# A change to a kernel

A Trainium2 kernel in raw Bass. Each change is traced through the code before it is run; then its result is given, and at the end why.

## The inputs

From the reference program:

~~~python
D_MODEL = 2048
BATCH = 1
SEQ = 256
DEPTH = 1
CHUNK = 64
EPS = 1e-6
N_MOD = 9
D_FF = 5632
SSD_D_INNER = 2048
SSD_HEAD_DIM = 64
SSD_HEADS = SSD_D_INNER // SSD_HEAD_DIM
SSD_GROUPS = 8
SSD_STATE = 128
SSD_CONV = 4
SSD_XBC = SSD_D_INNER + 2 * SSD_GROUPS * SSD_STATE
ATT_HEADS = 16
ATT_KV_HEADS = 4
ATT_HEAD_DIM = 128
ATT_WIDTH = ATT_HEADS * ATT_HEAD_DIM
ATT_KV_WIDTH = ATT_KV_HEADS * ATT_HEAD_DIM
IDX_HEADS = 16
IDX_HEAD_DIM = 64
TOPK_MAX = 256
Q_BLOCK = 128
ALIBI_MAX_BIAS = 8.0
N_BRANCH = 2
IN_SPLITS = (SSD_D_INNER, SSD_XBC, SSD_HEADS, ATT_WIDTH, ATT_KV_WIDTH, ATT_KV_WIDTH,
             IDX_HEADS * IDX_HEAD_DIM, IDX_HEAD_DIM, IDX_HEADS, N_BRANCH * D_MODEL)
D_IN_PROJ = sum(IN_SPLITS)
kernel_name = 'hybrid_ssd_dsa_macaron_block'
~~~

The reference program's inputs, by name, type and shape:

~~~text
x: float32 [1, 256, 2048]
c: float32 [1, 2048]
positions: int32 [1, 256]
w_ada: float32 [1, 2048, 18432]
b_ada: float32 [1, 18432]
norm_ffn1: float32 [1, 2048]
ffn1_w1: float32 [1, 2048, 5632]
ffn1_w3: float32 [1, 2048, 5632]
ffn1_w2: float32 [1, 5632, 2048]
norm_mix: float32 [1, 2048]
w_in: float32 [1, 2048, 14448]
ssd_conv_w: float32 [1, 4, 4096]
ssd_conv_b: float32 [1, 4096]
ssd_dt_bias: float32 [1, 32]
ssd_a_log: float32 [1, 32]
ssd_d: float32 [1, 32]
ssd_norm: float32 [1, 2048]
q_norm: float32 [1, 128]
k_norm: float32 [1, 128]
w_br_ssd: float32 [1, 2048, 2048]
w_br_att: float32 [1, 2048, 2048]
w_out: float32 [1, 2048, 2048]
norm_ffn2: float32 [1, 2048]
ffn2_w1: float32 [1, 2048, 5632]
ffn2_w3: float32 [1, 2048, 5632]
ffn2_w2: float32 [1, 5632, 2048]
~~~

## The kernel

This version passes the check below. Parts that the changes do not touch are left out, as marked.

~~~python
from contextlib import ExitStack
import numpy as np
import concourse.bass as bass
from concourse import mybir
F32 = mybir.dt.float32
F32R = mybir.dt.float32r
I32 = mybir.dt.int32
ALU = mybir.AluOpType
ACT = mybir.ActivationFunctionType
AX = mybir.AxisListType
P = 128
T = 256
HALF = T // P
D = 2048
KT = D // P
FF = 5632
NB = 512
FBLK = FF // NB
QB = D // NB
UNIT = 2 * NB
UPB = KT // 2
RAW = 4
SPLIT = 4
# ... lines 24 to 30 left out
ADA_FIRST = 4
# ... lines 32 to 47 left out
HD = 128
# ... lines 49 to 53 left out
class At:
    def __init__(self, n0, per=0, trip=0):
        self.n0, self.per, self.trip = n0, per, trip
    def __add__(self, k):
        return At(self.n0 + k, self.per, self.trip)
    def slot(self, ring):
        assert self.per % ring == 0
        return self.n0 % ring
    def count(self, each=1, plus=0):
        n = self.n0 // each + plus
        if self.per == 0:
            return n
        assert self.per % each == 0
        return self.trip * (self.per // each) + n
def build(nc, x, c, positions, w_ada, b_ada, norm_ffn1, ffn1_w1, ffn1_w3, ffn1_w2, norm_mix, w_in,
# ... lines 69 to 73 left out
    def place(name, offset, shape, dt=F32):
        return nc.alloc_sbuf_tensor_at(name, [P, *shape], dt, offset=origin + offset)
# ... lines 76 to 79 left out
    KB = 1024
    raw = place("raw", region(RAW * UNIT * 4), [RAW, UNIT])
    w_hi = place("w_hi", region(SPLIT * UNIT * 4), [SPLIT, UNIT], F32R)
    w_lo = place("w_lo", region(SPLIT * UNIT * 4), [SPLIT, UNIT], F32R)
    xT_hi = place("xT_hi", region(KT * T * 4), [KT, T], F32R)
    xT_lo = place("xT_lo", region(KT * T * 4), [KT, T], F32R)
    xT_raw = place("xT_raw", base[0] - KT * T * 4, [KT, T])
    at_h = region(16 * KB)
    h = place("h", at_h, [HALF, D])
    at_y = region(16 * KB)
    y = place("y", at_y, [HALF, D])
    vecT = place("vecT", region(114 * 4), [114])
    convT = place("convT", region(128 * 4), [128])
    badaT = place("badaT", region(144 * 4), [144])
    modT = place("modT", region(144 * 4), [144])
    cact = place("cact", region(KT * 4), [KT])
# ... lines 96 to 98 left out
    scale_col = place("scale_col", region(KT * 4), [KT])
# ... lines 100 to 104 left out
    key_pos = place("key_pos", region(T * 4), [T])
    key_chunk = place("key_chunk", region(T * 4), [T])
    query_pos = place("query_pos", region(8), [HALF])
    query_chunk = place("query_chunk", region(8), [HALF])
# ... lines 109 to 120 left out
    q_scale = place("q_scale", region(4), [1])
# ... lines 122 to 129 left out
    row_sum = place("row_sum", region(16), [2, HALF])
    row_inv = place("row_inv", region(16), [2, HALF])
    at_temp = base[0]
    ada_raw = place("ada_raw", at_temp, [ADA_RING, ADA_COLS])
    ada_acc = place("ada_acc", at_temp + 16 * KB, [ADA_COLS])
    silu_a = place("silu_a", at_temp + 20 * KB, [HALF, NB])
    act_tok = place("act_tok", at_temp + 24 * KB, [HALF, NB])
    aT_hi = place("aT_hi", at_temp + 28 * KB, [4, T], F32R)
# ... lines 138 to 143 stand in the diff
    pos_col = place("pos_col", at_temp + 39 * KB, [HALF], I32)
    xs = place("xs", at_temp + 20 * KB, [GROUPS, HALF, T])
    ki_tok = place("ki_tok", at_temp + 20 * KB, [HALF, 2, 64])
    zs = place("zs", at_temp + 36 * KB, [GROUPS, HALF, T])
    yT_hi = place("yT_hi", at_temp + 20 * KB, [KT, T], F32R)
    yT_lo = place("yT_lo", at_temp + 36 * KB, [KT, T], F32R)
    bT = place("bT", at_temp + 52 * KB, [GROUPS, T])
    cT = place("cT", at_temp + 60 * KB, [GROUPS, T])
    qiT = place("qiT", at_temp + 68 * KB, [IDX_H // 2, T])
    oT_hi = place("oT_hi", at_temp + 52 * KB, [KT, T], F32R)
    oT_lo = place("oT_lo", at_temp + 68 * KB, [KT, T], F32R)
    PADW = T + 4
    padded = place("padded", at_y, [2, 4, PADW])
    conv = place("conv", at_y + 9 * KB, [4, T])
    decay = place("decay", at_y, [3, 4, P])
    cb = place("cb", at_y + 6 * KB, [3, P])
    xdt = place("xdt", at_y + 8 * KB, [HALF, 4, 64])
    yg = place("yg", at_y + 10 * KB, [HALF, T])
    yg2 = place("yg2", at_y + 12 * KB, [HALF, T])
    qT = place("qT", at_y, [4, T])
    probs = place("probs", at_y + 4 * KB, [2, HALF, T])
    pT = place("pT", at_y + 8 * KB, [2, 2, T])
    sg0 = place("sg0", at_h, [HALF, NB])
    sg1 = place("sg1", at_h + 4 * KB, [HALF, NB])
    kT = place("kT", at_h + 8 * KB, [KVH, T])
    vt = place("vt", at_h + 12 * KB, [HALF, NB])
    qn = place("qn", at_temp, [HALF, NB])
    sq = place("sq", at_temp + 4 * KB, [HALF, NB])
    dist = place("dist", at_temp + 8 * KB, [HALF, T])
    score = place("score", at_temp + 10 * KB, [HALF, T])
    banned = place("banned", at_temp + 12 * KB, [HALF, T])
    rel = place("rel", at_temp + 14 * KB, [2, HALF, T])
    mT_hi = place("mT_hi", at_temp, [4, T], F32R)
    mT_lo = place("mT_lo", at_temp + 4 * KB, [4, T], F32R)
    h_dram = nc.dram_tensor("h_spill", (P, HALF, D), F32).ap()
    psum = ctx.enter_context(nc.psum_tensor("psum", [P, 8, NB], F32))
    def sem(name):
        return ctx.enter_context(nc.semaphore(name))
    raw_in = [sem(f"raw_in{k}") for k in range(RAW)]
    hi_ready = sem("hi_ready")
    split_ready = sem("split_ready")
    unit_done = sem("unit_done")
    ada_in = [sem(f"ada_in{k}") for k in range(ADA_RING)]
    ada_used = sem("ada_used")
# ... lines 188 to 193 stand in the diff
    cols_ready = sem("cols_ready")
    cact_ready = sem("cact_ready")
    squares = sem("squares")
    sums_ready = sem("sums_ready")
    staged = sem("staged")
    row_ready = sem("row_ready")
    mean_ready = sem("mean_ready")
    rstd_ready = sem("rstd_ready")
    xn_ready = sem("xn_ready")
    scale_ready = sem("scale_ready")
    xn_turned = sem("xn_turned")
# ... lines 205 to 213 left out
    y_zero = sem("y_zero")
# ... lines 215 to 219 left out
    pos_in = sem("pos_in")
    pos_ready = sem("pos_ready")
    q_scale_ready = sem("q_scale_ready")
    h_spilled = sem("h_spilled")
    h_loaded = sem("h_loaded")
    pads = sem("pads")
# ... lines 226 to 277 left out
    FFN_UNITS = FBLK * 3 * UPB
# ... lines 279 to 283 left out
    MIX = FFN_UNITS
    FRONT = MIX + UPB
    start = [MIX] + [FRONT + 3 + UPB * b for b in range(NW - 1)]
# ... lines 287 to 290 left out
    MEND = M1 + (QB - 1) * MBODY
# ... lines 292 to 297 left out
    ada_left = N_ADA - (ADA_FIRST + FBLK)
    ffn_base = [0, MEND + UPB]
# ... lines 300 to 305 left out
    mod_cols = lambda chunk: slice(chunk * KT, (chunk + 1) * KT)
    def rows_cols(w, row, cols):
        return w[row:row + 2 * P, cols].rearrange("(k p) n -> p k n", p=P)
    def ffn_sources(f, first, trip):
        w1, w3, w2 = ffn_w[f]
        if first:
# ... lines 312 to 347 left out
    def _(sp):
        def load_unit(n, source):
            s = n.slot(RAW)
            if n.n0 >= RAW:
                sp.wait_ge(split_ready, n.count(plus=1 - RAW))
            sp.dma_start(as2(raw[:, s, :]), source).then_inc(raw_in[s], 16)
        def load_ada(m, source):
            s = m.slot(ADA_RING)
            if m.n0 >= ADA_RING:
                sp.wait_ge(ada_used, m.count(plus=1 - ADA_RING))
            sp.dma_start(ada_raw[:, s, :], source).then_inc(ada_in[s], 16)
        for e in range(ADA_FIRST):
            for k in range(KT):
                load_ada(At(e * KT + k), ada_source(0, e, k))
# ... lines 362 to 367 stand in the diff
                if f or u >= RAW:
                    load_unit(At(n + u), source)
                if f == 0:
                    load_ada(At(ADA_FIRST * KT + u), ada_source(0, ADA_FIRST, u))
            with sp.Fori(0, FBLK - 1) as trip:
                for u, source in enumerate(ffn_sources(f, False, trip)):
                    load_unit(At(n + FIRST + u, BODY, trip), source)
                    if f == 0 and u < KT:
                        load_ada(At((ADA_FIRST + 1) * KT + u, KT, trip), ada_source(trip, ADA_FIRST + 1, u))
            for u, source in enumerate(ffn_w2_sources(ffn_w[f][2][(FBLK - 1) * NB:, :])):
                load_unit(At(n + FFN_UNITS - UPB + u), source)
            if f == 1:
                break
            mix_ada = (ADA_FIRST + FBLK) * KT
            for n in range(MIX, M0):
                if n in FRONT_SIZE:
                    s = At(n).slot(RAW)
                    k, w = FRONT_SIZE[n]
                    sp.wait_ge(split_ready, n + 1 - RAW)
                    sp.dma_start(raw[:, s, 0:k * w].rearrange("p (k n) -> p k n", k=k), mix_source(n)).then_inc(raw_in[s], 16)
                    continue
                load_unit(At(n), mix_source(n))
                if n < start[at_block["qi"]] and (n - (MIX if n < FRONT else FRONT + 3)) % 2:
                    load_ada(At(mix_ada), ada_source(0, mix_ada // KT, mix_ada % KT))
# ... lines 392 to 394 left out
            with sp.Fori(0, QB - 1) as trip:
# ... lines 396 to 399 left out
        for q in range(QB):
            cols = slice(q * NB, (q + 1) * NB)
            sp.wait_ge(h_ready, 2 * QB + q + 1)
            sp.dma_start(out[0].rearrange("(s p) d -> p s d", p=P)[:, :, cols], h[:, :, cols]).then_inc(stored, 16)
        sp.wait_ge(stored, 16 * QB)
    @block.gpsimd
    def _(pool):
        nc.gpsimd.memset(ident[:], 0.0).then_inc(consts, 1)
        nc.gpsimd.memset(upper[:], 1.0).then_inc(consts, 1)
        nc.gpsimd.memset(ones[:], 1.0).then_inc(consts, 1)
        nc.gpsimd.memset(mhalf[:], -0.5).then_inc(consts, 1)
        pool.wait_ge(consts, 4)
        nc.gpsimd.affine_select(out=ident[:], in_=ident[:], compare_op=ALU.not_equal, fill=1.0, base=0,
                                pattern=[[1, P]], channel_multiplier=-1).then_inc(consts, 1)
        nc.gpsimd.affine_select(out=upper[:], in_=upper[:], compare_op=ALU.is_ge, fill=0.0, base=0,
                                pattern=[[1, P]], channel_multiplier=-1).then_inc(consts, 1)
        means = [0]
        def inverse_root(dst, mid, src, size, signal):
            nc.gpsimd.tensor_scalar(mid, src, 1.0 / size, EPS, ALU.mult, ALU.add).then_inc(mean_ready, 1)
            means[0] += 1
            pool.wait_ge(mean_ready, means[0])
            nc.gpsimd.tensor_tensor(dst, mid, mhalf[:, 0:src.shape[-1]], ALU.pow).then_inc(signal, 1)
        def norm(f):
# ... lines 423 to 429 stand in the diff
                    pool.wait_ge(y_squares, g + 1)
                    inverse_root(y_rstd[:], y_base[:], y_sum[:], T, y_rstd_ready)
            for i, b in enumerate([at_block["k"]] + [at_block["q"] + j for j in range(4)]):
                if n == end[b] + 3:
# ... lines 434 to 444 stand in the diff
            rows(vecs[row:row + count, :], v[0].rearrange("(r n) -> r n", n=P))
            row += count
        rows(convs[:], ssd_conv_w[0].rearrange("j (r n) -> (j r) n", n=P))
        rows(badas[:, 0, :], b_ada[0][0:P * P].rearrange("(r n) -> r n", n=P))
        rows(badas[0:16, 1, :], b_ada[0][P * P:].rearrange("(r n) -> r n", n=P))
        def spread(dst, src):
            act.dma_start(dst, src.rearrange("(o n) -> o n", o=1).broadcast_to((P, src.shape[0]))).then_inc(pos_in, 16)
        spread(dt_bias[:], ssd_dt_bias[0])
        spread(a_exp[:], ssd_a_log[0])
        spread(skip[:], ssd_d[0])
# ... lines 455 to 461 stand in the diff
                done[0] += 1
        def cast(n):
            act.wait_ge(raw_in[n.slot(RAW)], n.count(each=RAW, plus=1) * 16)
            if n.n0 >= SPLIT:
                act.wait_ge(unit_done, n.count(plus=1 - SPLIT))
            size = UNIT
# ... lines 468 to 477 stand in the diff
                ins = nc.scalar.activation(y[:, half, cols], h[:, half, cols], ACT.Square,
                                           accum_out=ssum[:, half, q:q + 1])
            ins.then_inc(squares, 1)
        def stage(f, j):
            act.wait_ge(xn_turned, UPB * f + j + 1)
            bank = turn_bank(f, j)
            if f == 0:
                ins = nc.scalar.activation(xT_raw[:, 2 * j:2 * j + 2, :], psum[:, bank, :].rearrange("p (k t) -> p k t", k=2), ACT.Copy)
# ... lines 486 to 489 left out
            ins.then_inc(staged, 1)
        def norm_first():
            act.wait_ge(x_in, 16)
# ... lines 493 to 495 left out
            for half in range(HALF):
                nc.scalar.activation(y[:, half, :], h[:, half, :], ACT.Copy, scale=rstd[:, half:half + 1]).then_inc(xn_ready, 1)
            for j in range(UPB):
                stage(0, j)
            cast_units(SPLIT)
        def turn_tail(f, n):
            for q in range(QB):
                cast_units(n + 2 * q + 5)
# ... lines 504 to 510 left out
                cast_units(n + 2 * q + 6)
                stage(f, 2 * q + 1)
        def norm(f):
            for j in range(UPB):
                act.wait_ge(xm_ready, UPB * f + j + 1)
                if f == 0:
                    ins = nc.scalar.activation(xT_hi[:, 2 * j:2 * j + 2, :], norm_tmp[:, j % 2], ACT.Copy)
                else:
                    for k in range(2):
                        col = mod_cols((0, 3, 6)[f]).start + 2 * j + k
# ... lines 521 to 526 stand in the diff
                ins = nc.scalar.activation(silu_a[:, s, :], psum[:, s, :], ACT.Silu)
            ins.then_inc(silu_ready, 1)
        def act_hi(o):
            act.wait_ge(act_turned, o.count(plus=1))
            for j in range(2):
                ins = nc.scalar.activation(aT_hi[:, 2 * j:2 * j + 2, :], psum[:, 4 + j, :].rearrange("p (k t) -> p k t", k=2), ACT.Copy)
            ins.then_inc(ahi_ready, 1)
        def ffn(f):
            n0 = ffn_base[f]
            o0 = f * FBLK
            cast_units(n0 + UPB + LAG)
            act.wait_ge(unit_done, n0 + UPB)
            silu(At(o0))
            cast_units(n0 + FIRST)
# ... lines 541 to 548 left out
            done[0] = n0 + FFN_UNITS - UPB
            cast_units(n0 + FFN_UNITS - UPB + LAG)
            act_hi(At(o0 + FBLK - 1))
            if f == 0:
                turn_tail(1, n0 + FFN_UNITS - UPB)
            cast_units(n0 + FFN_UNITS + (SPLIT if f == 0 else 0))
        def pair(b):
            return 2 * (b % 2)
        def conv_in(b):
            act.wait_ge(unit_done, end[b])
            act.wait_ge(pads, 1)
# ... lines 560 to 565 left out
            for j in range(2):
                src = psum[:, pair(b) + j, :].rearrange("p (k t) -> p k t", k=2)
                nc.scalar.activation(padded[:, b % 2, 2 * j:2 * j + 2, 3:3 + T], src, ACT.Copy)
            channel = {"xs": 0, "b": 16, "c": 24}[kind[b]] + 4 * WBLOCKS[b][1]
            for k in range(4):
                ins = nc.scalar.activation(conv[:, k, :], psum[:, pair(b) + k // 2, (k % 2) * T:(k % 2 + 1) * T],
                                           ACT.Identity, scale=convT[:, 96 + channel + k:97 + channel + k],
                                           bias=vecT[:, 80 + channel + k:81 + channel + k])
            ins.then_inc(pair_read[b % 2], 1)
        def conv_silu(b):
# ... lines 576 to 578 left out
            first = 0 if kind[b] == "xs" else 4 * i
            nc.scalar.activation(dst[:, first:first + 4, :], conv[:], ACT.Silu).then_inc(conv_out, 1)
# ... lines 581 to 588 left out
        def z_out(b):
            i = WBLOCKS[b][1]
            act.wait_ge(unit_done, end[b])
            for half in range(HALF):
                ins = nc.scalar.activation(zs[:, 2 * i:2 * i + 2, half, :], by_group(pair(b) + half), ACT.Silu)
            ins.then_inc(pair_read[b % 2], 1)
        def front_out():
# ... lines 596 to 598 left out
            nc.scalar.activation(wi[:], key_weight[:, :, 64:80], ACT.Copy, scale=float((64 * IDX_H) ** -0.5))
# ... lines 600 to 626 left out
        def k_out():
            act.wait_ge(head_turned, 1)
            act.wait_ge(h_spilled, 16)
            for j in range(2):
                ins = nc.scalar.activation(kT[:, 2 * j:2 * j + 2, :], psum[:, 5 + j, :].rearrange("p (k t) -> p k t", k=2),
                                           ACT.Copy, scale=vecT[:, 113:114])
            ins.then_inc(head_ready, 1)
        def q_out(i, j):
            act.wait_ge(head_turned, 1 + 2 * i + j + 1)
            act.wait_ge(q_scale_ready, 1)
            nc.scalar.activation(qT[:, 2 * j:2 * j + 2, :], psum[:, 7, :].rearrange("p (k t) -> p k t", k=2),
                                 ACT.Copy, scale=q_scale[:, 0:1]).then_inc(head_ready, 1)
# ... lines 639 to 653 left out
        def y_hi_out(g):
            act.wait_ge(y_turned, g + 1)
            for k in range(2):
                ins = nc.scalar.activation(yT_hi[:, 2 * g + k, :], psum[:, 4, k * T:(k + 1) * T], ACT.Copy,
                                           scale=vecT[:, 64 + 2 * g + k:65 + 2 * g + k])
# ... lines 659 to 688 left out
        def mixer():
            for n in range(MIX, M1):
                cast_units(n + 1)
# ... lines 692 to 751 left out
            done[0] = MEND
            cast_units(MEND + SPLIT - 1)
# ... lines 754 to 765 left out
    def _(dve):
        done = [0]
        def sub(n):
# ... lines 769 to 772 left out
            nc.vector.tensor_tensor(w_lo[:, n.slot(SPLIT), 0:size], raw[:, n.slot(RAW), 0:size],
                                    w_hi[:, n.slot(SPLIT), 0:size], ALU.subtract).then_inc(split_ready, 1)
        def sub_units(upto):
            while done[0] < upto:
                sub(At(done[0]))
                done[0] += 1
        def ada_add(m, k):
            dve.wait_ge(ada_in[m.slot(ADA_RING)], m.count(each=ADA_RING, plus=1) * 16)
            src = ada_raw[:, m.slot(ADA_RING), :]
            if k == 0:
                if m.n0:
                    dve.wait_ge(ada_summed, m.count(each=KT))
                nc.vector.tensor_scalar(ada_acc[:], src, cact[:, 0:1], None, ALU.mult).then_inc(ada_used, 1)
            else:
                dve.wait_ge(ada_used, m.count())
                nc.vector.scalar_tensor_tensor(out=ada_acc[:], in0=src, scalar=cact[:, k:k + 1], in1=ada_acc[:],
                                               op0=ALU.mult, op1=ALU.add).then_inc(ada_used, 1)
        def mod_out(e, bank):
# ... lines 791 to 823 stand in the diff
        def scale_out(f):
            dve.wait_ge(mod_ready, (4, 10, 16)[f])
            nc.vector.scalar_tensor_tensor(out=scale_col[:], in0=modT[:, mod_cols((1, 4, 7)[f])], scalar=1.0,
# ... lines 827 to 838 stand in the diff
                dve.wait_ge(xhi_ready, UPB * f + j + 1)
                if f == 0:
                    ins = nc.vector.tensor_tensor(xT_lo[:, 2 * j:2 * j + 2, :], norm_tmp[:, j % 2], xT_hi[:, 2 * j:2 * j + 2, :],
                                                  ALU.subtract)
                else:
                    for k in range(2):
                        col = 2 * j + k
                        ins = nc.vector.scalar_tensor_tensor(out=xT_lo[:, col, :], in0=norm_tmp[:, j % 2, k, :],
# ... lines 847 to 849 left out
            for j in range(UPB):
                if j >= 2:
                    dve.wait_ge(xlo_ready, UPB * f + j - 1)
                if f == 0:
                    for k in range(2):
                        col = 2 * j + k
                        ins = nc.vector.tensor_scalar(norm_tmp[:, j % 2, k, :], xT_raw[:, col, :], scale_col[:, col:col + 1],
                                                      modT[:, shift + col:shift + col + 1], ALU.mult, ALU.add)
                else:
                    dve.wait_ge(staged, UPB * f + j + 1)
                    rows = psum[:, 4:5, 0:T].broadcast_to((P, 2, T))
                    ins = nc.vector.tensor_tensor(norm_tmp[:, j % 2], xT_raw[:, 2 * j:2 * j + 2, :], rows, ALU.mult)
# ... lines 862 to 872 stand in the diff
            if o.n0:
                dve.wait_ge(act_turned, o.count())
            for s in range(HALF):
                ins = nc.vector.tensor_tensor(act_tok[:, s, :], silu_a[:, s, :], psum[:, 2 + s, :], ALU.mult)
            ins.then_inc(prod_ready, 1)
        def act_lo(o):
            dve.wait_ge(ahi_ready, o.count(plus=1))
            for j in range(2):
# ... lines 881 to 884 left out
        def y_add(o, q, n):
            bank = 6 if q % 2 == 0 else 4
            dve.wait_ge(unit_done, n.count())
            if o.n0 in (0, Y_MIX, Y_ADDS[1]) or o.per:
                dve.wait_ge(y_zero, 1 if o.n0 < Y_MIX else 2 if o.n0 < Y_ADDS[1] else 3)
            if o.n0:
                dve.wait_ge(y_added, o.count())
            for s in range(HALF):
                ins = nc.vector.tensor_tensor(y[:, s, q * NB:(q + 1) * NB], psum[:, bank + s, :],
                                              y[:, s, q * NB:(q + 1) * NB], ALU.add)
            ins.then_inc(y_added, 1)
        def ffn(f):
            n0 = ffn_base[f]
            o0 = f * FBLK
            for u in range(FIRST):
                sub_units(n0 + u + 1)
                if f == 0:
                    ada_add(At(ADA_FIRST * KT + u), u)
            if f == 0:
                mod_out(At(ADA_FIRST), 6)
            with dve.Fori(0, FBLK - 1) as trip:
                for u in range(BODY):
                    n = At(n0 + FIRST, BODY, trip)
                    sub(n + u)
                    if f == 0 and u < KT:
                        ada_add(At((ADA_FIRST + 1) * KT + u, KT, trip), u)
                    if u == 2:
                        prod(At(o0, 1, trip), n)
                    if u == 7:
# ... lines 914 to 917 left out
                    if f == 0 and u == 22:
                        mod_out(At(ADA_FIRST + 1, 1, trip), 6)
            done[0] = n0 + FFN_UNITS - UPB
            n = At(done[0])
            sub_units(n.n0 + LAG)
            if f == 0:
                scale_out(1)
            prod(At(o0 + FBLK - 1), n)
            act_lo(At(o0 + FBLK - 1))
# ... lines 927 to 933 stand in the diff
                    if k == 1:
                        dve.wait_ge(h_loaded, 16)
                dve.wait_ge(y_added, adds + q + 1)
                cols = slice(q * NB, (q + 1) * NB)
                gate = psum[:, q:q + 1, :].broadcast_to((P, HALF, NB))
                nc.vector.scalar_tensor_tensor(out=y[:, :, cols], in0=gate, scalar=factor, in1=y[:, :, cols],
                                               op0=ALU.mult, op1=ALU.mult).then_inc(gated, 1)
                dve.wait_ge(gated, k * QB + q + 1)
# ... lines 942 to 944 left out
        def conv_tap(b, j):
            if j == 0:
                dve.wait_ge(pair_read[b % 2], b // 2 + 1)
                dve.wait_ge(pads, 1)
            channel = {"xs": 0, "b": 16, "c": 24}[kind[b]] + 4 * WBLOCKS[b][1]
            for k in range(4):
# ... lines 951 to 953 left out
                nc.vector.scalar_tensor_tensor(out=conv[:, k, :], in0=padded[:, b % 2, k, j:j + T],
                                               scalar=convT[:, col:col + 1], in1=conv[:, k, :],
                                               op0=ALU.mult, op1=ALU.add).then_inc(taps, 1)
# ... lines 957 to 961 left out
        def dt_first():
# ... lines 963 to 965 left out
            dt_do(nc.vector.scalar_tensor_tensor(out=sp_e[:], in0=sp_v[:], scalar=-1.0, in1=sp_v[:], op0=ALU.mult, op1=ALU.max))
        def dt_rest():
# ... lines 968 to 970 left out
            dt_do(nc.vector.tensor_tensor(sp_s[:], sp_s[:], sp_e[:], ALU.mult))
            dt_do(nc.vector.tensor_tensor(sp_e[:], sp_s[:], sp_s[:], ALU.mult))
            dt_do(nc.vector.tensor_scalar(sp_p[:], sp_e[:], 1.0 / 17.0, None, ALU.mult))
            for k in range(15, 1, -2):
                dt_do(nc.vector.scalar_tensor_tensor(out=sp_p[:], in0=sp_p[:], scalar=1.0 / k, in1=sp_e[:],
                                                     op0=ALU.add, op1=ALU.mult))
            dt_do(nc.vector.scalar_tensor_tensor(out=sp_p[:], in0=sp_p[:], scalar=1.0, in1=sp_s[:],
                                                 op0=ALU.add, op1=ALU.mult))
            dt_do(nc.vector.tensor_scalar(sp_v[:], sp_v[:], 0.0, None, ALU.max))
            dt_do(nc.vector.scalar_tensor_tensor(out=dt[:], in0=sp_p[:], scalar=2.0, in1=sp_v[:],
                                                 op0=ALU.mult, op1=ALU.add))
            dve.wait_ge(a_exp_ready, 1)
            nc.vector.scalar_tensor_tensor(out=dta[:], in0=dt[:], scalar=-1.0,
                                           in1=a_exp[:].rearrange("p (o n) -> p o n", o=1).broadcast_to((P, HALF, SSD_H)),
                                           op0=ALU.mult, op1=ALU.mult).then_inc(dta_ready, 1)
        def cum_out():
            dve.wait_ge(cum_ready, 1)
            dt_do(nc.vector.tensor_scalar(acum[:, 0:2, :], psum[:, 4, 0:64].rearrange("p (s n) -> p s n", s=2),
                                          -1.0, None, ALU.mult))
            nc.vector.tensor_tensor(acum[:, 2, :], psum[:, 4, 64:96], acum[:, 0, :], ALU.add).then_inc(acum_ready, 1)
        def ssd_segments(g):
# ... lines 992 to 1000 left out
            nc.vector.tensor_tensor(cb[:, 0, :], psum[:, 4, 0:P], upper[:], ALU.mult)
            nc.vector.tensor_copy(cb[:, 1, :], psum[:, 4, P:2 * P])
            nc.vector.tensor_tensor(cb[:, 2, :], psum[:, 4, 2 * P:3 * P], upper[:], ALU.mult).then_inc(seg_ready, 1)
# ... lines 1004 to 1006 left out
        def ssd_mask(g):
# ... lines 1008 to 1010 left out
            nc.vector.tensor_tensor(xdt[:], heads4(xs[:, g]), per_head(dt, g), ALU.mult)
            for j in range(3):
                ins = nc.vector.tensor_tensor(decay[:, j], decay[:, j], cb[:, j:j + 1, :].broadcast_to((P, 4, P)), ALU.mult)
            ins.then_inc(masked_ready, 1)
        def ssd_gate(g):
# ... lines 1016 to 1021 left out
            nc.vector.tensor_tensor(heads4(yg[:]), heads4(xs[:, g]), skips, ALU.mult).then_inc(y_step, 1)
# ... lines 1023 to 1026 left out
            nc.vector.tensor_tensor(yg[:], yg2[:], zs[:, g], ALU.mult).then_inc(y_gated, 1)
        def ssd_norm_out(g):
            dve.wait_ge(y_rstd_ready, g + 1)
            for half in range(HALF):
                ins = nc.vector.tensor_scalar(yg2[:, half, :], yg[:, half, :], y_rstd[:, half:half + 1], None, ALU.mult)
            ins.then_inc(y_normed, 1)
        def y_lo_out(g):
            dve.wait_ge(y_hi, g + 1)
            for k in range(2):
                ins = nc.vector.scalar_tensor_tensor(out=yT_lo[:, 2 * g + k, :], in0=psum[:, 4, k * T:(k + 1) * T],
                                                     scalar=vecT[:, 64 + 2 * g + k:65 + 2 * g + k],
                                                     in1=yT_hi[:, 2 * g + k, :], op0=ALU.mult, op1=ALU.subtract)
            ins.then_inc(y_lo, 1)
        def head_sum(i):
            dve.wait_ge(sq_ready, i + 1)
            nc.vector.tensor_reduce(h_sum[:], sq[:].rearrange("p s (k d) -> p (s k) d", d=HD), AX.X, ALU.add).then_inc(head_sums, 1)
        def head_norm(i, b):
# ... lines 1044 to 1046 left out
            for half in range(HALF):
                r = h_rstd[:, 4 * half:4 * half + 4].rearrange("p (k o) -> p k o", o=1).broadcast_to((P, 4, HD))
                ins = nc.vector.tensor_tensor(qn[:, half, :].rearrange("p (k d) -> p k d", k=4),
                                              psum[:, pair(b) + half, :].rearrange("p (k d) -> p k d", k=4), r, ALU.mult)
            ins.then_inc(pair_read[b % 2], 1)
        def index_add(j):
            dve.wait_ge(rel_ready, j + 1)
            for e in range(2):
                for half in range(HALF):
                    head = 2 * j + e
                    i = 2 * head + half
                    if i < 2:
                        ins = nc.vector.tensor_scalar(score[:, half, :], rel[:, e, half, :], wi[:, half, head:head + 1], None, ALU.mult)
                    else:
                        dve.wait_ge(score_step, i - 1)
                        ins = nc.vector.scalar_tensor_tensor(out=score[:, half, :], in0=rel[:, e, half, :],
                                                             scalar=wi[:, half, head:head + 1], in1=score[:, half, :],
                                                             op0=ALU.mult, op1=ALU.add)
# ... lines 1065 to 1071 left out
        def admit():
            dve.wait_ge(score_step, 4 * 8)
            dve.wait_ge(pos_ready, 3)
            for half in range(HALF):
                top_do(nc.vector.tensor_scalar(banned[:, half, :], key_chunk[:], query_chunk[:, half:half + 1], NEG,
                                               ALU.is_gt, ALU.mult))
            for half in range(HALF):
                top_do(nc.vector.tensor_scalar(dist[:, half, :], key_pos[:], query_pos[:, half:half + 1], None,
                                               ALU.subtract))
            top_wait()
            top_do(nc.vector.scalar_tensor_tensor(out=dist[:], in0=dist[:], scalar=-1.0, in1=dist[:],
                                                  op0=ALU.mult, op1=ALU.max))
# ... lines 1084 to 1092 left out
        def top_out():
            top_wait()
            top_do(nc.vector.tensor_scalar(score[:], score[:], TAKEN, MASKED, ALU.not_equal, ALU.mult))
            top_do(nc.vector.scalar_tensor_tensor(out=dist[:], in0=banned[:], scalar=-1.0, in1=dist[:], op0=ALU.mult, op1=ALU.add))
            top_wait()
            nc.vector.tensor_tensor(dist[:], dist[:], score[:], ALU.add).then_inc(dist_ready, 1)
        def logits_out(a):
# ... lines 1100 to 1105 left out
            nc.vector.scalar_tensor_tensor(out=probs[:, a % 2], in0=dist[:], scalar=-slope,
                                           in1=psum[:, 5, :].rearrange("p (s t) -> p s t", s=2),
                                           op0=ALU.mult, op1=ALU.add).then_inc(logit_step, 1)
            dve.wait_ge(logit_step, a + 1)
            nc.vector.tensor_reduce(row_max[:, a % 2, :], probs[:, a % 2], AX.X, ALU.max, negate=True).then_inc(logits_ready, 1)
        def probs_norm(a):
# ... lines 1112 to 1114 left out
            nc.vector.tensor_tensor(probs[:, a % 2], probs[:, a % 2],
                                    row_inv[:, a % 2, :].rearrange("p (s o) -> p s o", o=1).broadcast_to((P, HALF, T)),
                                    ALU.mult).then_inc(probs_ready, 1)
# ... lines 1118 to 1120 left out
        def merge_ssd(n, b):
            dve.wait_ge(unit_done, n.count())
            dve.wait_ge(pair_read[0], (b + NW // 2 + 1).count() if not b.per else At(NW // 2 + 1 + 2 * b.n0, 2, b.trip).count())
            for half in range(HALF):
                ins = nc.vector.tensor_tensor(sg0[:, half, :], sg0[:, half, :], psum[:, half, :], ALU.mult)
            ins.then_inc(pair_read[0], 1)
        def merge_att(n, b):
            dve.wait_ge(unit_done, n.count())
            dve.wait_ge(pair_read[1], (b + NW // 2 + 1).count() if not b.per else At(NW // 2 + 1 + 2 * b.n0, 2, b.trip).count())
            for half in range(HALF):
                ins = nc.vector.tensor_tensor(sg1[:, half, :], sg1[:, half, :], psum[:, 2 + half, :], ALU.mult)
# ... lines 1132 to 1141 left out
        def mixer():
            mix_ada = (ADA_FIRST + FBLK) * KT
            for n in range(MIX, M1):
                sub_units(n + 1)
                if n not in FRONT_SIZE and n < start[at_block["qi"]] and (n - (MIX if n < FRONT else FRONT + 3)) % 2:
                    ada_add(At(mix_ada), mix_ada % KT)
                    mix_ada += 1
                for i in range(ada_left):
                    if n == start[4 * (i + 1)] + 4:
                        mod_out(At(ADA_FIRST + FBLK + i), 7)
# ... lines 1152 to 1196 left out
                if n == M1 - 1:
                    dve.wait_ge(o_done, HEADS)
                    nc.vector.memset(y[:], 0.0).then_inc(y_zero, 1)
# ... lines 1200 to 1212 left out
            done[0] = MEND
            sub_units(MEND + LAG)
# ... lines 1215 to 1225 left out
    def _(pe):
        def turn(dst, src, rows_=P):
            return nc.tensor.transpose(dst, src, ident[0:rows_, 0:rows_])
        def unit(n, hi, lo, kt, bank, first, last):
            pe.wait_ge(split_ready, n.count(plus=1))
            s = n.slot(SPLIT)
            for half in range(HALF):
                toks = slice(half * P, (half + 1) * P)
                for k in range(2):
                    whi, wlo = w_hi[:, s, k * NB:(k + 1) * NB], w_lo[:, s, k * NB:(k + 1) * NB]
                    o = psum[:, bank + half, :]
                    a, b = first and k == 0, last and k == 1
# ... lines 1238 to 1242 left out
            for j in range(8):
                ins = nc.tensor.matmul(psum[:, bank, j:j + 1], ada_acc[:, j * P:(j + 1) * P], ones[:, 0:1],
                                       start=True, stop=True)
            ins.then_inc(ada_summed, 1)
        def turn_act(o):
            pe.wait_ge(prod_ready, o.count(plus=1))
            for k in range(4):
                for half in range(HALF):
# ... lines 1251 to 1258 stand in the diff
        turn(psum[:, 0, 384:400], badas[0:16, 1, :], 16).then_inc(rows_turned, 1)
        def turn_x(f, j, src):
            bank = turn_bank(f, j)
            for k in range(2):
                for half in range(HALF):
# ... lines 1264 to 1278 stand in the diff
                pe.wait_ge(staged, UPB * f + (1 if j == 1 else j - 1))
            turn_x(f, j, h)
        def turn_tail(f, u):
            if u >= 4:
                turn_h(f, u - 4)
            if u == UPB:
                for j in range(5, UPB):
                    turn_h(f, j)
# ... lines 1287 to 1291 left out
        def ffn(f):
            n0 = ffn_base[f]
# ... lines 1294 to 1299 left out
            if f == 0:
                pe.wait_ge(ada_used, (ADA_FIRST + 1) * KT)
                sum_ada(6)
            with pe.Fori(0, FBLK - 1) as trip:
# ... lines 1304 to 1306 left out
                for u in range(UPB):
                    if u == 5:
                        pe.wait_ge(y_added, At(Y_ADDS[f], QB, trip).count()) if f else pe.wait_ge(y_zero, 1)
                        turn_act(o)
                    unit(n + u, xT_hi, xT_lo, 2 * u, 0, u == 0, u == UPB - 1)
                for q in range(QB):
                    bank = 6 if q % 2 == 0 else 4
                    if q == 0:
                        pe.wait_ge(alo_ready, o.count(plus=1))
                        if f == 0:
                            pe.wait_ge(mod_ready, At(ADA_FIRST + 1, 1, trip).count())
# ... lines 1318 to 1321 left out
                for u in range(UPB):
                    if u == 4:
                        pe.wait_ge(y_added, At(Y_ADDS[f] + 4, QB, trip).count())
                        if f == 0:
                            pe.wait_ge(ada_used, At((ADA_FIRST + 2) * KT, KT, trip).count())
                            sum_ada(6)
                    unit(n + (2 * UPB + u), xT_hi, xT_lo, 2 * u, 2, u == 0, u == UPB - 1)
            n = At(n0 + FFN_UNITS - UPB)
# ... lines 1330 to 1332 left out
            if f == 0:
                pe.wait_ge(mod_ready, ADA_FIRST + FBLK)
# ... lines 1335 to 1344 left out
        def fm_unit(n, kt, bank, first, last):
            pe.wait_ge(split_ready, n + 1)
            s = n % SPLIT
            for j in range(4):
                o = psum[:, bank + j // 2, (j % 2) * T:(j % 2 + 1) * T]
                for k in range(2):
                    cols = slice(k * NB + j * P, k * NB + (j + 1) * P)
                    a, b = first and k == 0 and j % 2 == 0, last and k == 1
# ... lines 1353 to 1356 left out
        def three(o, ah, al, bh, bl, first, last):
            nc.tensor.matmul(o, ah, bh, start=first, stop=False, skip_group_check=True)
            nc.tensor.matmul(o, ah, bl, start=False, stop=False, skip_group_check=True)
            return nc.tensor.matmul(o, al, bh, start=False, stop=last, skip_group_check=True)
        def front_unit(n):
            pe.wait_ge(split_ready, n + 1)
            s = n % SPLIT
            if n == FRONT:
                for half in range(HALF):
                    toks = slice(half * P, (half + 1) * P)
                    for k in range(KT):
                        w = slice(k * SSD_H, (k + 1) * SSD_H)
                        ins = three(psum[:, 4, half * SSD_H:(half + 1) * SSD_H], xT_hi[:, k, toks], xT_lo[:, k, toks],
                                    w_hi[:, s, w], w_lo[:, s, w], k == 0 and half == 0, k == KT - 1)
            else:
                for kk in range(8):
                    k = 8 * (n - FRONT - 1) + kk
                    w = slice(kk * 80, kk * 80 + 80)
                    for half in range(HALF):
                        toks = slice(half * P, (half + 1) * P)
                        ins = three(psum[:, 4, 64 + half * 80:64 + (half + 1) * 80], xT_hi[:, k, toks], xT_lo[:, k, toks],
                                    w_hi[:, s, w], w_lo[:, s, w], False, k == KT - 1)
            ins.then_inc(unit_done, 1)
        def spread_gate(chunk):
            for k in range(KT):
                col = chunk * KT + k
# ... lines 1383 to 1385 left out
        def plain(o, a, b, first=True, last=True):
            return nc.tensor.matmul(o, a, b, start=first, stop=last)
        def turn_xs(b):
# ... lines 1389 to 1392 left out
            for half in range(HALF):
                for k in range(4):
                    ins = turn(psum[:, 4 + half, k * P:(k + 1) * P], conv[:, k, half * P:(half + 1) * P])
# ... lines 1396 to 1432 left out
        def turn_y(g):
            pe.wait_ge(y_normed, g + 1)
            pe.wait_ge(seg_ready, min(g + 2, GROUPS))
            for k in range(2):
                for half in range(HALF):
                    ins = turn(psum[:, 4, k * T + half * P:k * T + (half + 1) * P], yg2[:, half, k * P:(k + 1) * P])
# ... lines 1439 to 1453 left out
        def turn_heads(heads, bank):
            for i, k in enumerate(heads):
                for half in range(HALF):
                    ins = turn(psum[:, bank, i * T + half * P:i * T + (half + 1) * P], qn[:, half, k * HD:(k + 1) * HD])
# ... lines 1458 to 1476 left out
        def turn_probs(a):
# ... lines 1478 to 1480 left out
            for k in range(2):
                for half in range(HALF):
                    ins = turn(psum[:, 6, k * T + half * P:k * T + (half + 1) * P], probs[:, a % 2, half, k * P:(k + 1) * P])
            ins.then_inc(probs_turned, 1)
        def attend(a):
# ... lines 1486 to 1491 left out
            for k in range(2):
                ins = plain(psum[:, 4, 0:T], vt[:, k, g * HD:(g + 1) * HD], pT[:, a % 2, k, :], k == 0, k == 1)
            ins.then_inc(o_done, 1)
        def turn_merged(b, adds=None):
# ... lines 1496 to 1500 left out
            for k in range(4):
                for half in range(HALF):
                    ins = turn(psum[:, 4 + k // 2, (k % 2) * T + half * P:(k % 2) * T + (half + 1) * P],
# ... lines 1504 to 1515 left out
        def mixer():
            for n in range(MIX, M0):
                for i in range(ada_left):
                    if n == start[4 * (i + 1)] + 2:
                        pe.wait_ge(ada_used, (ADA_FIRST + FBLK + i + 1) * KT)
# ... lines 1521 to 1530 left out
                if n == FRONT + 3 + 8:
                    pe.wait_ge(front_read, 1)
                    for half in range(HALF):
                        ins = turn(psum[:, 5, half * P:(half + 1) * P], ki_tok[:, half].rearrange("p e n -> p (e n)"))
# ... lines 1535 to 1628 left out
~~~

## The check

Each version is built for the chip and then run in the instruction-level simulator with its race detector on. The run must end, and the outputs must be finite and agree with the reference within bounds. A version can fail by a data race, a semaphore race, a deadlock, NaN or inf, wrong values, a read of memory that it has not written, or a refusal by the build. The simulator fills memory that was never written with NaN and refuses most reads of bytes that still belong to an earlier tile.

## Change 1, to the kernel above

~~~diff
--- before.py
+++ after.py
@@ -138,6 +138,7 @@
     aT_lo = place("aT_lo", at_temp + 32 * KB, [4, T], F32R)
     norm_tmp = place("norm_tmp", at_temp + 20 * KB, [2, 2, T])
     vecs = place("vecs", at_temp + 36 * KB, [P])
+    c_row = place("c_row", at_temp + 39 * KB + 64, [P])
     convs = place("convs", at_temp + 36 * KB + 512, [P])
     badas = place("badas", at_temp + 37 * KB, [2, P])
     pos_row = place("pos_row", at_temp + 38 * KB, [T], I32)
@@ -188,6 +189,9 @@
     ada_summed = sem("ada_summed")
     mod_ready = sem("mod_ready")
     rows_in = sem("rows_in")
+    c_in = sem("c_in")
+    c_turned = sem("c_turned")
+    c_ready = sem("c_ready")
     x_in = sem("x_in")
     consts = sem("consts")
     rows_turned = sem("rows_turned")
@@ -362,6 +366,8 @@
                 if e == 0 and k == ADA_RING - 1:
                     for u, source in enumerate(ffn_sources(0, True, 0)[0:RAW]):
                         load_unit(At(u), source)
+            if e == 0:
+                sp.dma_start(h[:], x[0].rearrange("(s p) d -> p s d", p=P)).then_inc(x_in, 16)
         for f in range(2):
             n = ffn_base[f]
             for u, source in enumerate(ffn_sources(f, True, 0)):
@@ -423,7 +429,11 @@
             pool.wait_ge(sums_ready, f + 1)
             inverse_root(rstd[:], rbase[:], row_sums[:], D, rstd_ready)
         norm(0)
+        pool.wait_ge(xn_turned, UPB)
+        nc.gpsimd.memset(y[:], 0.0).then_inc(y_zero, 1)
         norm(1)
+        pool.wait_ge(squares, 2 * QB)
+        nc.gpsimd.memset(padded[:, :, :, 0:3], 0.0).then_inc(pads, 1)
         for n in range(MIX, M1):
             for g in range(GROUPS):
                 if n == ssd_start[g] + 9:
@@ -434,11 +444,14 @@
                     pool.wait_ge(head_sums, i + 1)
                     inverse_root(h_rstd[:], h_base[:], h_sum[:], HD, head_rstd)
         norm(2)
+        pool.wait_ge(squares, 3 * QB)
+        nc.gpsimd.memset(y[:], 0.0).then_inc(y_zero, 1)
     @block.scalar
     def _(act):
         done = [0]
         def rows(dst, src):
             act.dma_start(dst, src).then_inc(rows_in, 16)
+        act.dma_start(c_row[0:KT, :], c[0].rearrange("(r n) -> r n", n=P)).then_inc(c_in, 16)
         row = 0
         for v, count in ((c, 16), (norm_ffn1, 16), (norm_mix, 16), (norm_ffn2, 16), (ssd_norm, 16),
                          (ssd_conv_b, 32), (q_norm, 1), (k_norm, 1)):
@@ -455,7 +468,6 @@
         spread(pos_row[:], positions[0])
         act.dma_start(pos_col[:], positions[0].rearrange("(s p) -> p s", p=P),
                       allow_slow_non_contiguous=True).then_inc(pos_in, 16)
-        act.dma_start(h[:], x[0].rearrange("(s p) d -> p s d", p=P)).then_inc(x_in, 16)
         def cast_units(upto):
             while done[0] < upto:
                 cast(At(done[0]))
@@ -468,10 +480,10 @@
             if n.per == 0 and n.n0 in FRONT_SIZE:
                 size = FRONT_SIZE[n.n0][0] * FRONT_SIZE[n.n0][1]
             nc.scalar.activation(w_hi[:, n.slot(SPLIT), 0:size], raw[:, n.slot(RAW), 0:size], ACT.Copy).then_inc(hi_ready, 1)
-        act.wait_ge(cols_ready, 1)
+        act.wait_ge(c_ready, 1)
+        nc.scalar.activation(cact[:], vecT[:, 0:KT], ACT.Silu).then_inc(cact_ready, 1)
         act.wait_ge(pos_in, 16 * 5)
         nc.scalar.activation(a_exp[:], a_exp[:], ACT.Exp).then_inc(a_exp_ready, 1)
-        nc.scalar.activation(cact[:], vecT[:, 0:KT], ACT.Silu).then_inc(cact_ready, 1)
         def square(f, q):
             cols = slice(q * NB, (q + 1) * NB)
             for half in range(HALF):
@@ -521,6 +533,8 @@
                         ins = nc.scalar.activation(xT_hi[:, 2 * j + k, :], norm_tmp[:, j % 2, k, :], ACT.Identity,
                                                    bias=modT[:, col:col + 1])
                 ins.then_inc(xhi_ready, 1)
+                if j:
+                    cast_units((0, MIX, ffn_base[1])[f] + j + 2)
         def silu(o):
             act.wait_ge(prod_ready, o.count()) if o.n0 else None
             for s in range(HALF):
@@ -791,33 +805,39 @@
             cols = bass.ds(e.count() * 8, 8) if e.per else slice(e.n0 * 8, e.n0 * 8 + 8)
             dve.wait_ge(ada_summed, e.count(plus=1))
             nc.vector.tensor_tensor(modT[:, cols], psum[:, bank, 0:8], badaT[:, cols], ALU.add).then_inc(mod_ready, 1)
-        dve.wait_ge(rows_turned, 1)
-        nc.vector.tensor_copy(vecT[:], psum[:, 0, 0:114])
-        nc.vector.tensor_copy(convT[:], psum[:, 0, 128:256])
-        nc.vector.tensor_copy(badaT[:], psum[:, 0, 256:400]).then_inc(cols_ready, 1)
-        dve.wait_ge(cact_ready, 1)
-        dve.wait_ge(cols_ready, 1)
-        dve.wait_ge(pos_in, 16 * 5)
-        nc.vector.tensor_scalar(q_scale[:], vecT[:, 112:113], float(HD ** -0.5), None, ALU.mult).then_inc(q_scale_ready, 1)
-        nc.vector.tensor_copy(key_pos[:], pos_row[:])
-        nc.vector.tensor_copy(query_pos[:], pos_col[:]).then_inc(pos_ready, 1)
-        dve.wait_ge(pos_ready, 1)
-        nc.vector.tensor_scalar(pos_row[:], pos_row[:], 6, None, ALU.arith_shift_right)
-        nc.vector.tensor_scalar(pos_col[:], pos_col[:], 6, None, ALU.arith_shift_right).then_inc(pos_ready, 1)
-        dve.wait_ge(pos_ready, 2)
-        nc.vector.tensor_copy(key_chunk[:], pos_row[:])
-        nc.vector.tensor_copy(query_chunk[:], pos_col[:]).then_inc(pos_ready, 1)
+        dve.wait_ge(c_turned, 1)
+        nc.vector.tensor_copy(vecT[:, 0:KT], psum[:, 1, 0:KT]).then_inc(c_ready, 1)
+        def columns():
+            dve.wait_ge(rows_turned, 1)
+            nc.vector.tensor_copy(vecT[:, KT:114], psum[:, 0, KT:114])
+            nc.vector.tensor_copy(convT[:], psum[:, 0, 128:256])
+            nc.vector.tensor_copy(badaT[:], psum[:, 0, 256:400]).then_inc(cols_ready, 1)
+        def position_rows():
+            dve.wait_ge(pos_in, 16 * 5)
+            dve.wait_ge(cols_ready, 1)
+            nc.vector.tensor_scalar(q_scale[:], vecT[:, 112:113], float(HD ** -0.5), None, ALU.mult).then_inc(q_scale_ready, 1)
+            nc.vector.tensor_copy(key_pos[:], pos_row[:])
+            nc.vector.tensor_copy(query_pos[:], pos_col[:]).then_inc(pos_ready, 1)
+            dve.wait_ge(pos_ready, 1)
+            nc.vector.tensor_scalar(pos_row[:], pos_row[:], 6, None, ALU.arith_shift_right)
+            nc.vector.tensor_scalar(pos_col[:], pos_col[:], 6, None, ALU.arith_shift_right).then_inc(pos_ready, 1)
+            dve.wait_ge(pos_ready, 2)
+            nc.vector.tensor_copy(key_chunk[:], pos_row[:])
+            nc.vector.tensor_copy(query_chunk[:], pos_col[:]).then_inc(pos_ready, 1)
         def sum_squares(f):
             dve.wait_ge(squares, QB * (f + 1))
             nc.vector.tensor_reduce(row_sums[:], ssum[:], AX.X, ALU.add).then_inc(sums_ready, 1)
-        for k in range(KT):
-            ada_add(At(k), k)
-            if k == 6:
-                sum_squares(0)
-        for e in range(1, ADA_FIRST):
+        dve.wait_ge(cact_ready, 1)
+        for e in range(ADA_FIRST):
             for k in range(KT):
                 ada_add(At(e * KT + k), k)
-                if k == 0:
+                if e == 0 and k == 8:
+                    columns()
+                if e == 0 and k == 12:
+                    position_rows()
+                if e == 1 and k == 10:
+                    sum_squares(0)
+                if e and k == 0:
                     mod_out(At(e - 1), 0)
         sub_units(SPLIT)
         mod_out(At(ADA_FIRST - 1), 0)
@@ -827,12 +847,14 @@
                                            in1=vecT[:, 16 * (f + 1):16 * (f + 1) + KT], op0=ALU.add,
                                            op1=ALU.mult).then_inc(scale_ready, 1)
         def norm(f):
+            first = (0, MIX, ffn_base[1])[f]
             if f == 0:
                 scale_out(0)
                 dve.wait_ge(scale_ready, 1)
                 dve.wait_ge(staged, UPB)
             else:
                 sum_squares(f)
+                sub_units(first + 2)
                 dve.wait_ge(row_ready, f)
             shift = mod_cols((0, 3, 6)[f]).start
             def lo(j):
@@ -862,11 +884,8 @@
                 ins.then_inc(xm_ready, 1)
                 if j:
                     lo(j - 1)
+                    sub_units(first + j + 2)
             lo(UPB - 1)
-            if f == 1:
-                nc.vector.memset(padded[:, :, :, 0:3], 0.0).then_inc(pads, 1)
-            else:
-                nc.vector.memset(y[:], 0.0).then_inc(y_zero, 1)
         def prod(o, n):
             dve.wait_ge(unit_done, n.count())
             dve.wait_ge(silu_ready, o.count(plus=1))
@@ -927,7 +946,7 @@
             finish(At(n.n0), Y_ADDS[f] + (FBLK - 1) * QB, 2 * f, 0.5)
         def finish(n, adds, k, factor):
             for q in range(QB):
-                sub_units(min(n.n0 + 2 * q + 4, ffn_base[1] + FFN_UNITS))
+                sub_units(n.n0 + min(2 * q + 4, UPB))
                 y_add(At(adds + q), q, n + (2 * q + 2))
                 if q == 0:
                     dve.wait_ge(gate_ready, k + 1)
@@ -1251,8 +1270,10 @@
                     ins = turn(psum[:, 4 + k // 2, (k % 2) * T + half * P:(k % 2) * T + (half + 1) * P],
                                act_tok[:, half, k * P:(k + 1) * P])
             ins.then_inc(act_turned, 1)
+        pe.wait_ge(consts, 6)
+        pe.wait_ge(c_in, 16)
+        turn(psum[:, 1, 0:KT], c_row[0:KT, :], KT).then_inc(c_turned, 1)
         pe.wait_ge(rows_in, 16 * 11)
-        pe.wait_ge(consts, 6)
         turn(psum[:, 0, 0:114], vecs[0:114, :], 114)
         turn(psum[:, 0, 128:256], convs[:])
         turn(psum[:, 0, 256:384], badas[:, 0, :])
@@ -1264,15 +1285,16 @@
                     ins = turn(psum[:, bank, k * T + half * P:k * T + (half + 1) * P],
                                src[:, half, (2 * j + k) * P:(2 * j + k + 1) * P])
             ins.then_inc(xn_turned, 1)
-        pe.wait_ge(xn_ready, 2)
-        for j in range(UPB):
-            if j >= 2:
-                pe.wait_ge(staged, j - 1)
-            turn_x(0, j, y)
         for e in range(ADA_FIRST):
             pe.wait_ge(ada_used, (e + 1) * KT)
             pe.wait_ge(mod_ready, e) if e else pe.wait_ge(cols_ready, 1)
             sum_ada(0)
+            if e == 1:
+                pe.wait_ge(xn_ready, 2)
+                for j in range(UPB):
+                    if j >= 2:
+                        pe.wait_ge(staged, j - 1)
+                    turn_x(0, j, y)
         def turn_h(f, j):
             pe.wait_ge(h_ready, (f - 1) * QB + j // 2 + 1)
             if j:
~~~

### Trace

1. The hunks in order.
   - `c_row`: 512 bytes at `at_temp + 39 KB + 64`.
   - Semaphores `c_in`, `c_turned`, `c_ready`.
   - The load of `h` moves from the scalar queue to sync, after the sixteen `load_ada` of e = 0.
   - Pool gains `memset(y)` after `norm(0)` and `norm(2)`, and `memset(padded)` after `norm(1)`.
   - Scalar loads `c_row`, then waits on `c_ready` instead of `cols_ready`.
   - Scalar `norm` gains `cast_units(first + j + 2)`.
   - Vector splits its column copies, moves `columns()` and `position_rows()` into the ada loop, and moves `sum_squares(0)` to e = 1, k = 10.
   - Vector `norm` gains `sub_units(first + 2)` and `sub_units(first + j + 2)`, and loses its memsets.
   - `finish` caps its subtractions at `n.n0 + UPB`.
   - Tensor transposes `c_row` into bank 1, and runs `turn_x(0, ...)` after e = 1.

2. Are the bytes of `c_row` shared? `pos_row` holds 38 to 39 KB, and `pos_col` holds 8 bytes from 39 KB. `c_row` begins 64 bytes further on. Its 16 rows arrive under `c_in`, and the transpose `turn(psum[:, 1, 0:KT], c_row[0:KT, :], KT)` waits for 16, and for `consts` 6 before using `ident`. It writes 128 partitions by 16 columns. Nothing unwritten is read.

3. Do the moved column copies leave readers uncovered? Vector copies columns 0:16 after `c_turned`, and scalar reads them after `c_ready`. `columns()` runs at k = 8 after `rows_turned`, which needs `rows_in` 176: eight vectors, `convs` and two `badas`, so 11 loads. Tensor waits on `cols_ready` before `sum_ada(0)`. Scalar's later reads of `convT` follow `unit_done`, and those matmuls come after tensor's `cols_ready` wait. That chain closes the dropped scalar wait.

4. Can moving `turn_x` after e = 1 collide in bank 0 with `mod_out(1, 0)`? `turn_bank` is left out. In the old order the turns for j = 6 and 7 were followed by `sum_ada(0)` with only `staged` 6 waited on, so a pair of alternating banks including 0 would already have raced there. The printed lines therefore point to banks other than 0. For bank 1, vector's copy precedes `c_ready`, `cact_ready` and the first `ada_used`, which tensor awaits.

5. Does loading `h` late on sync block anything? Ada load 15 waits for `ada_used` 12. Vector reaches 12 through `columns()` at k = 8, which depends on rows only. At k = 12 `position_rows()` needs `pos_in` and `cols_ready`, neither of which uses `h`. `sum_squares(0)` is at e = 1, k = 10, by which time the `h` load has been issued. Nothing cycles here.

6. Are Pool's memsets ordered? The first waits for `xn_turned` 8, so tensor has finished reading `y`. The `padded` memset waits for `squares` 8 and the last `y` memset for `squares` 12, each after scalar's Square writes into `y`. `y_zero` is raised by Pool, then vector at `M1 - 1`, then Pool. Vector awaited 1 before its own increment, and the third follows the mixer's adds, which waited for 2. No wait can be met by the wrong increment.

7. Does `finish` with its lower cap starve anyone? With n = MIX - 8, q = 0, 1, 2, 3 give 4, 6, 8, 8. All units below MIX are split by q = 2. Scalar's `turn_tail` casts up to n + 12 = MIX + 4, and the raw load of MIX + 3 needs `split_ready` MIX, which is met. `norm(1)` then splits MIX and MIX + 1 before its loop.

8. Can the new casts and subtractions inside `norm(0)` get their raw data? `first` is 0. Before it, `cast_units(SPLIT)` and `sub_units(SPLIT)` handle units 0 to 3. By hand: j = 1 asks for 3 units and j = 2 for 4, so nothing new is done. j = 3 asks for 5, hence unit 4; j = 4 asks for 6, hence unit 5; j = 7 asks for 9.

9. The sync queue after its first 64 ada loads runs, for f = 0: `if f or u >= RAW: load_unit(At(n + u), source)` and then, for every u, `load_ada(At(ADA_FIRST * KT + u), ...)`. The ring: `ada_raw` sits below `ada_acc` at 16 KB, and `ADA_COLS` is 8 × 128 = 1024 floats from `sum_ada`, so 4 KB a slot and at most 4 slots.

10. Trips with a ring of 4, waiting for `m + 1 - 4`: u = 0 to 3 issue ada 64, 65, 66, 67, waiting for `ada_used` 61 to 64. The first 64 adds satisfy these. u = 4 issues `load_unit(4)`, which needs `split_ready` 1 and has it, and then `load_ada(68)`, which waits for `ada_used` 65. Unit 5 is behind that wait on the same queue. A smaller ring would block sooner.

11. Who raises `ada_used` to 65? Only vector's `ada_add(At(ADA_FIRST * KT + u), u)` with u = 0, in `ffn(0)`. Its call site is left out, but `ffn(0)` consumes the normalized activations that `norm(0)` produces, and its program follows `norm(0)` on vector. Within `norm(0)` no `ada_add` is called.

12. Vector at j = 4 calls `sub_units(6)`: `sub(5)` needs scalar's high part of unit 5. Scalar at j = 4 calls `cast_units(6)`: `cast(5)` waits for `raw_in[1]` at `(5 // 4 + 1) * 16` = 32. Only `load_unit(5)` brings that value from 16 to 32. So sync waits for vector's add 64, vector waits for scalar's cast 5, and scalar waits for sync's load 5.

13. Could another path release it? The old `norm(0)` took no unit beyond 3, so vector reached `ffn(0)` and alternated adds with subtractions, matching sync's alternation. The new loop asks for units up to 8 without taking any ada load. Unit 4 at j = 3 gets through because its load precedes ada 68; unit 5 has no such luck. In `norm(1)` and `norm(2)` the question differs, but execution does not reach them.

14. The moved `h` load, the bank 1 transpose and Pool's memsets hold on the printed lines. The wait cycle at j = 4 of `norm(0)` does not depend on timing: it occurs on every schedule, before any output is written. The forecast is a run that stops with sync, scalar, vector and then tensor all waiting.

Verdict before the run: it deadlocks (chance of passing: 4 in 100).

### Result

The version deadlocked.

~~~text
DeadlockException: Deadlock detected!
simulate(): machine quiescent with 29 timeline(s) still parked — deadlock:
  core 0 I-1701: parked on SemWait { wait: SyncWait { sync_type: semaphore, id: 124, ant_name: Some("sums_ready"), wait_mode: sem_ge_imm, wait_value: Some(2), wait_reg: None }, receive_overhead_ns: 35 }
  core 0 I-1837: parked on SemWait { wait: SyncWait { sync_type: semaphore, id: 101, ant_name: Some("raw_in1"), wait_mode: sem_ge_imm, wait_value: Some(32), wait_reg: None }, receive_overhead_ns: 4 }
  core 0 I-286: parked on SemWait { wait: SyncWait { sync_type: semaphore, id: 111, ant_name: Some("ada_used"), wait_mode: sem_ge_imm, wait_value: Some(65), wait_reg: None }, receive_overhead_ns: 0 }
[cut]
~~~

## Trying a fix

Step 12 found it. I-1837 is scalar's `cast(5)`, waiting for `raw_in1` 32; I-286 is sync's `load_ada` 68, waiting for `ada_used` 65. I-1701, Pool at `sums_ready` 2, only follows. `norm(0)` must take no unit beyond 3, on scalar and vector alike.

~~~diff
--- before.py
+++ after.py
@@ -534,5 +534,5 @@
                                                    bias=modT[:, col:col + 1])
                 ins.then_inc(xhi_ready, 1)
-                if j:
+                if f and j:
                     cast_units((0, MIX, ffn_base[1])[f] + j + 2)
         def silu(o):
@@ -885,5 +885,6 @@
                 if j:
                     lo(j - 1)
-                    sub_units(first + j + 2)
+                    if f:
+                        sub_units(first + j + 2)
             lo(UPB - 1)
         def prod(o, n):
~~~

With both guards, `norm(0)` ends on units 0 to 3 and `ffn(0)` alternates additions and subtractions as sync loads them. `norm(1)` reaches unit `MIX + 8`; the four ada loads before it need at most `ada_used` 240, which `ffn(0)` supplies. `norm(2)` has no ada load. The risk is the left-out tensor waits: casts four units ahead need each mixer or ffn unit to wait only for its own `xlo_ready`. The races of moved memsets are untested too. Chance of passing: 77 in 100.

The patched version passed the check.

The run confirms that the guards cure the cycle and that the looks-ahead in `norm(1)` and `norm(2)` complete; the patched version was not run on a chip. The cause's "must take no unit beyond 3" is too strong: unit 4 is loaded before ada 68. The forecast's "only for its own `xlo_ready`", on left-out waits, is too: a slightly later one would do. The overlap of later splits with `norm(0)` is given up; making ada additions inside it is an alternative.

## Why change 1 failed

On an in-order issuing queue, a load is reachable only once every wait ahead of it can be met; with the queue's order and its waits left as they are, work moved earlier has to bring along, or stay behind, the consumers that those waits count. Here that is ada addition 64 for unit 5, since ada load 68 waits for `ada_used` 65; the additions of 65 to 68 are not needed for it. The rule comes from the code's waits. Before the change, vector's `ffn(0)` alternated `sub_units` with `ada_add`, matching sync's order. The Trainium skill's page on debugging hangs names unsatisfiable semaphore waits as a cause, so a chip would hang too (not run).

The trace in hindsight. The forecast before the first run was right, and steps 10 to 12 decided it. Step 13 left out one condition: `cast(4)` also waits for `unit_done` 1, so tensor had to finish unit 0 first; scalar's arrival at `cast(5)` shows that it did. Step 4 inferred the banks of the left-out `turn_bank`, step 11 rested on a left-out call site, and step 9 bounded a ring size that is not printed. The printed 65 alone does not settle that size, since a ring of any size first stops there; but scalar was past unit 4, so sync got as far as u = 4, which with the bound of step 9 leaves four slots. Pool parked on its second sum shows that `xn_turned` reached 8. Step 13 left `norm(1)` and `norm(2)` open: the patched version keeps their new casts and subtractions, and the changes of steps 2 to 7, and all of them hold together in the simulator.

To carry over. When work that consumes one stream is moved earlier on an engine, list the loads of every stream sharing its in-order issuing queue, and check that each wait queued ahead of the load that the moved work needs can be met by consumers that run before that work.
